# A change to a kernel

A Trainium2 kernel in Tile. Each change is traced through the code before it is run; then its result is given, and at the end why.

## The inputs

From the reference program:

~~~python
D_MODEL = 1024
BATCH = 1
SEQ = 256
DEPTH = 2
D_FF = 2816
FFN_RES = 0.5
EPS = 1e-6
SSM_HEADS = 16
SSM_HEAD_DIM = 64
SSM_D = SSM_HEADS * SSM_HEAD_DIM
SSM_GROUPS = 4
SSM_STATE = 128
SSM_CONV = 4
SSM_CHUNK = 128
SSM_XBC = SSM_D + 2 * SSM_GROUPS * SSM_STATE
MLA_HEADS = 8
MLA_Q_RANK = 384
MLA_KV_RANK = 256
MLA_NOPE = 64
MLA_ROPE = 32
MLA_QK = MLA_NOPE + MLA_ROPE
MLA_V = 64
ROPE_THETA = 10000.0
SWA_Q_HEADS = 8
SWA_KV_HEADS = 2
SWA_HD = 64
SWA_WINDOW = 128
GLA_HEADS = 4
GLA_DK = 64
GLA_DV = 128
GLA_RANK = 16
GLA_TAU = 16.0
GLA_CHUNK = 64
Q_BLOCK = 128
IN_EVEN = SSM_D + SSM_XBC + SSM_HEADS + MLA_Q_RANK + MLA_KV_RANK + MLA_ROPE
OUT_EVEN = SSM_D + MLA_HEADS * MLA_V
IN_ODD = (SWA_Q_HEADS * SWA_HD + 2 * SWA_KV_HEADS * SWA_HD
          + 2 * GLA_HEADS * GLA_DK + GLA_HEADS * GLA_DV + GLA_RANK + GLA_HEADS * GLA_DV)
OUT_ODD = SWA_Q_HEADS * SWA_HD + GLA_HEADS * GLA_DV
N_EVEN = (DEPTH + 1) // 2
N_ODD = DEPTH // 2
_first_inputs = setup_inputs
~~~

The reference program's inputs, by name, type and shape:

~~~text
x: float32 [1, 256, 1024]
positions: int32 [1, 256]
pre_norm: float32 [2, 1024]
pre_w_gate: float32 [2, 1024, 2816]
pre_w_up: float32 [2, 1024, 2816]
pre_w_down: float32 [2, 2816, 1024]
mix_norm: float32 [2, 1024]
post_norm: float32 [2, 1024]
post_w_gate: float32 [2, 1024, 2816]
post_w_up: float32 [2, 1024, 2816]
post_w_down: float32 [2, 2816, 1024]
e_w_in: float32 [1, 1024, 3760]
e_conv_w: float32 [1, 4, 2048]
e_conv_b: float32 [1, 2048]
e_dt_bias: float32 [1, 16]
e_a_log: float32 [1, 16]
e_d_skip: float32 [1, 16]
e_ssm_norm: float32 [1, 1024]
e_q_a_norm: float32 [1, 384]
e_w_q_b: float32 [1, 384, 768]
e_kv_a_norm: float32 [1, 256]
e_w_kv_b: float32 [1, 256, 1024]
e_q_norm: float32 [1, 96]
e_k_norm: float32 [1, 96]
e_w_out: float32 [1, 1536, 1024]
o_w_in: float32 [1, 1024, 2320]
o_q_norm: float32 [1, 64]
o_k_norm: float32 [1, 64]
o_sinks: float32 [1, 8]
o_w_gate_b: float32 [1, 16, 256]
o_gate_bias: float32 [1, 256]
o_gla_norm: float32 [1, 128]
o_w_out: float32 [1, 1024, 1024]
~~~

## The kernel

This version passes the check below. Parts that the changes do not touch are left out, as marked.

~~~python
import numpy as np
import concourse.bass as bass
import concourse.tile as tile
from concourse import mybir
dt = mybir.dt
F32 = dt.float32
F32R = dt.float32r
BF16 = dt.bfloat16
I32 = dt.int32
AF = mybir.ActivationFunctionType
ALU = mybir.AluOpType
X = mybir.AxisListType.X
P = 128
S = 256
D = 1024
KT = D // P
FF = 2816
NF = FF // P
G0 = 4
LAG = 6
TURN = 8
EPS = 1e-6
BIG = 1e30
TWO_PI = 2.0 * np.pi
LOG1P = [1.0, -0.4999990165233612, 0.3332996368408203, -0.24954134225845337, 0.1967593878507614,
         -0.15305590629577637, 0.10603651404380798, -0.056959498673677444, 0.01985144428908825,
         -0.0032440212089568377]
ROW = {}
_c = 0
for _n, _w in (("dt_bias", 16), ("a_log", 16), ("d_skip", 16), ("q_a", 384), ("kv_a", 256), ("q_rope", 32),
               ("k_rope", 32), ("inv", 16), ("swa_q", 64), ("swa_k", 64), ("sinks", 8), ("gla", 128)):
    ROW[_n] = slice(_c, _c + _w)
    _c += _w
ROW_N = _c
SQ = {n: slice(i * P, (i + 1) * P) for i, n in enumerate(("ident", "u", "u64"))}
def two_pi_parts():
    parts, rest = [], TWO_PI
    for _ in range(3):
        m, e = np.frexp(rest)
        p = float(np.ldexp(np.floor(m * 4096), e - 12))
        parts.append(p)
        rest -= p
    return parts + [rest]
class Stream:
    def __init__(self, nc, pool, flat, raw_bufs, bufs):
        self.nc, self.pool, self.flat = nc, pool, flat
# ... lines 47 to 49 left out
    def load(self, widths):
        nc = self.nc
        res = []
        for i, x in enumerate(widths):
            raw = self.pool.tile([P, x], F32, tag="raw", name=f"raw{self.n}_{i}", bufs=self.raw_bufs)
            nc.sync.dma_start(out=raw, in_=self.flat[self.off:self.off + P * x].rearrange("(p w) -> p w", w=x))
# ... lines 56 to 62 stand in the diff
        return res
class Net:
    def __init__(self, tc, edge, big, sb, wp, ps, args):
        self.tc, self.nc = tc, tc.nc
        self.edge, self.big, self.sb, self.ps, self.args = edge, big, sb, ps, args
        self.st = Stream(self.nc, wp, args["w"], 4, 8)
# ... lines 69 to 72 left out
    def blk(self, shape, name, dtype=F32, grp="b"):
        size = int(np.prod(shape[1:])) * 4
        tag, bufs = next((t, n) for t, m, n in self.POOLS[grp] if size <= m)
        return self.big.tile(shape, dtype, tag=tag, name=f"{name}_{self.uid()}", bufs=bufs)
    def small(self, shape, name, dtype=F32, bufs=1):
        return self.sb.tile(shape, dtype, tag="s_" + name, name=f"{name}_{self.uid()}", bufs=bufs)
    def bank(self, shape, name):
        return self.ps.tile(shape, F32, tag="ps", name=f"p_{name}_{self.uid()}", bufs=4)
    def sbank(self, shape, name, grp="b"):
        return self.ps.tile(shape, F32, tag="p" + grp, name=f"m_{name}_{self.uid()}", bufs=2)
    tbank = sbank
    def transpose(self, out, in_):
        k = in_.shape[0]
        return self.nc.tensor.transpose(out, in_, self.ident[:k, :k])
    def order(self, later, earlier):
        self.tc.add_manual_dep(later.ins, earlier.ins.name,
                               mybir.DependencyInfo(mybir.DependencyClass.NoSync, mybir.DependencyReason.DATA), reason="order")
    def in_turn(self, run):
        for a, b in zip(run, run[1:]):
            self.order(b, a)
    POOLS = {"a": (("a4", 4096, 9),), "b": (("b1", 1024, 2), ("b2", 2048, 4), ("b4", 4096, 13))}
    def constants(self):
        nc, a = self.nc, self.args
        self.sq = self.sb.tile([P, 3 * P], F32, tag="sq", name="sq", bufs=1)
        nc.gpsimd.dma_start(out=self.sq, in_=a["sq"])
        self.ident = self.sq[:, SQ["ident"]]
        self.mhalf = self.small([P, 8], "mhalf")
        nc.gpsimd.memset(self.mhalf, -0.5)
    def constants_more(self):
        nc, a = self.nc, self.args
        self.row = self.sb.tile([P, ROW_N], F32, tag="row", name="row", bufs=1)
        nc.gpsimd.dma_start(out=self.row, in_=a["row"].partition_broadcast(P))
        self.conv = self.small([P, 16, 5], "conv")
        nc.gpsimd.dma_start(out=self.conv, in_=a["conv"])
        kq = self.small([96, 2], "kq")
        nc.gpsimd.dma_start(out=kq, in_=a["kq"])
# ... lines 109 to 119 left out
        nc.scalar.copy(out=self.identb, in_=self.ident)
# ... lines 121 to 123 left out
        after = out_[:, 0]
# ... lines 125 to 136 left out
    def rope_tables(self):
# ... lines 138 to 149 left out
        for _ in range(2):
# ... lines 151 to 165 left out
        for nm, row in (("q", "q_rope"), ("k", "k_rope")):
            g = self.row[:, ROW[row]]
            cg = self.small([P, 2, 2, 16], "cg" + nm)
            sg = self.small([P, 2, 2, 16], "sg" + nm)
# ... lines 170 to 180 left out
    def split(self, hi, lo, src):
        self.nc.scalar.copy(out=hi, in_=src)
        self.nc.vector.tensor_tensor(out=lo, in0=src, in1=hi.bitcast(F32), op=ALU.subtract)
    def power(self, out, in_):
        self.pow = self.nc.gpsimd.tensor_tensor(out=out, in0=in_, in1=self.mhalf[:, :in_.shape[1]], op=ALU.pow)
# ... lines 186 to 188 left out
    def hk(hT, k):
        return hT[k // 2][:, k % 2, 0, :], hT[k // 2][:, k % 2, 1, :]
    def norm(self, x, t, g, hT):
        nc = self.nc
        ss = self.small([P, 4], "ss", bufs=2)
        junk = self.small([P, 512], "junk")
        for h in range(2):
            nc.scalar.activation(out=junk, in_=x[:, h * 512:(h + 1) * 512], func=AF.Square, scale=1.0 / 32,
                                 accum_out=ss[:, h:h + 1])
# ... lines 198 to 201 left out
        for h in range(2):
# ... lines 203 to 205 left out
            for j in range(4):
                last = self.transpose(tp[:, j, :], h_[:, h * 512 + j * P:h * 512 + (j + 1) * P])
# ... lines 208 to 213 left out
    def mm_tok(self, out, at, ks, t, w, first, last):
        mm = self.nc.tensor.matmul
        c = slice(t * P, (t + 1) * P)
        for i, k in enumerate(ks):
# ... lines 218 to 221 left out
            mm(out, al, wh, start=False, stop=False)
            mm(out, ah, wl, start=False, stop=last and i == len(ks) - 1)
    def in_tok(self, out, hT, t, w, n, per):
        for s, (hi, lo) in enumerate(w):
            ww = [(hi[:, j * n:(j + 1) * n], lo[:, j * n:(j + 1) * n]) for j in range(per)]
            self.mm_tok(out, lambda k: self.hk(hT, k), range(per * s, per * s + per), t, ww, s == 0, s == len(w) - 1)
    def in_ch(self, out, hT, w):
        mm = self.nc.tensor.matmul
        hi, lo = w
        for k in range(KT):
            cs = slice(k * P, (k + 1) * P)
            xh, xl = self.hk(hT, k)
# ... lines 234 to 246 stand in the diff
        acc = [[self.bank([P, 512], "acc") for _ in range(2)] for _ in range(2)]
        def step(k, w, t, halves=(0, 1)):
            ah, al = at(k, t)
            for h in halves:
                s = slice(h * 512, (h + 1) * 512)
                o = acc[t][h]
                first = nc.tensor.matmul(o, ah, w[0][:, s], start=k == 0, stop=False)
                nc.tensor.matmul(o, al, w[0][:, s], start=False, stop=False)
                nc.tensor.matmul(o, ah, w[1][:, s], start=False, stop=k == nk - 1)
                if t and turned and 2 * (k - nk + lag) + h >= turn:
                    self.order(first, turned.pop(0))
# ... lines 258 to 279 left out
    def ffn(self, hT, x, after):
        nc, st = self.nc, self.st
        act = [[self.blk([P, 4, S], f"act{s}{i}", F32R, grp="ab"[s == "l" and i > 1]) for i in range(6)] for s in "hl"]
        n0 = G0 * P
        wg = [s for _ in range(2) for s in st.load([2 * n0, 2 * n0])]
        wu = [s for _ in range(2) for s in st.load([2 * n0, 2 * n0])]
        for t in range(2):
            pg, pu = self.bank([P, n0], "g"), self.bank([P, n0], "u")
            self.in_tok(pg, hT, t, wg, n0, 2)
            self.in_tok(pu, hT, t, wu, n0, 2)
# ... lines 290 to 306 stand in the diff
            nc.scalar.activation(out=sg, in_=sg, func=AF.Silu)
            nc.vector.tensor_tensor(out=sg, in0=sg, in1=v[:, 1, :], op=ALU.mult)
            self.split(act[0][f // 4][:, f % 4, :], act[1][f // 4][:, f % 4, :], sg)
        def at(k, t):
# ... lines 311 to 319 stand in the diff
        for c in LOG1P[-2::-1]:
            nc.vector.scalar_tensor_tensor(out=acc, in0=acc, scalar=c, in1=e, op0=ALU.add, op1=ALU.mult)
        return acc
    def attend(self, t, pt, v, out):
        nc = self.nc
        o = self.sbank([P, 4, P], "att_o", "a")
        for j in range(4):
            for b in range(t + 1):
                for e in range(2):
                    h = 2 * j + e
                    nc.tensor.matmul(o[64 * e:64 * e + 64, j, :], v(b, h), pt(b, h), start=b == 0, stop=b == t, skip_group_check=True)
        self.split(out[0], out[1], o)
    def normalize(self, p, den):
        n, k = p.shape[1:]
# ... lines 334 to 346 stand in the diff
                nc.scalar.copy(out=pt[:, 4 * j:4 * j + 4, :], in_=tp)
        return pt
    def conv_silu(self, c, b, out):
        nc = self.nc
        cw = self.conv[:, c, :]
        v = self.small([P, S], "cv", bufs=3)
        nc.scalar.activation(out=v, in_=b, func=AF.Identity, scale=cw[:, 3:4], bias=cw[:, 4:5])
        for s in (1, 2, 3):
            nc.vector.scalar_tensor_tensor(out=v[:, s:], in0=b[:, :S - s], scalar=cw[:, 3 - s:4 - s], in1=v[:, s:],
                                           op0=ALU.mult, op1=ALU.add)
        th = self.small([P, S], "cth", bufs=2)
        self.tanh = nc.scalar.activation(out=th, in_=v, func=AF.Tanh)
        return nc.vector.scalar_tensor_tensor(out=out, in0=th, scalar=1.0, in1=v, op0=ALU.add, op1=ALU.mult)
    def apply_rope(self, out, x, t, which, nh):
        nc = self.nc
        cg, sg = self.rope[which]
        tmp = self.small([P, nh, 2, 16], f"rtmp{nh}")
        for h in range(2):
# ... lines 365 to 371 stand in the diff
        u = self.sq[:, SQ["u"]]
        w1 = [s for _ in range(2) for s in st.load([800, 800])]
        w2 = [s for _ in range(2) for s in st.load([576, 576])]
        dtv = self.small([P, 2, 16], "dtv")
        pe = self.small([P, 2, 32], "pe")
        ssn = self.small([P, 2, 4], "ssn")
# ... lines 378 to 380 left out
        for t in range(2):
            c = slice(t * P, (t + 1) * P)
            pq, pk = self.bank([P, 400], "qa"), self.bank([P, 288], "kva")
            self.in_tok(pq, hT, t, w1, 400, 2)
            self.in_tok(pk, hT, t, w2, 288, 2)
            nc.vector.tensor_tensor(out=dtv[:, t, :], in0=pq[:, :16], in1=row[:, ROW["dt_bias"]], op=ALU.add)
            junk = self.small([P, 512], "junk")
# ... lines 388 to 394 stand in the diff
            nc.vector.scalar_tensor_tensor(out=qn[:, :384], in0=pq[:, 16:], scalar=rsn[:, t, 0:1], in1=row[:, ROW["q_a"]], op0=ALU.mult, op1=ALU.mult)
            nc.vector.scalar_tensor_tensor(out=qn[:, 384:], in0=pk[:, :256], scalar=rsn[:, t, 1:2], in1=row[:, ROW["kv_a"]], op0=ALU.mult, op1=ALU.mult)
            tp = self.tbank([P, 3, P], "qaT", "a")
            for j in range(3):
                self.transpose(tp[:, j, :], qn[:, j * P:(j + 1) * P])
            self.split(qaT[0][:, :, c], qaT[1][:, :, c], tp)
            tp = self.tbank([P, 2, P], "kvT", "a")
            for j in range(2):
                self.transpose(tp[:, j, :], qn[:, (3 + j) * P:(4 + j) * P])
            self.split(kvT[:, 0, :, c], kvT[:, 1, :, c], tp)
        BC = [self.blk([P, 4, S], n) for n in ("BT", "CT")]
        def xbc(c, out):
            w = st.load([D])[0]
            b = self.bank([P, S], "xbc")
            self.in_ch(b, hT, w)
# ... lines 410 to 416 stand in the diff
        sq = self.small([P, 2, 8], "sqs")
        for t in range(2):
            qn = self.blk([P, 8, 96], "qnat", grp="a")
            qr = self.blk([P, 8, 2, 16], "qr")
            for j in range(2):
                b = self.bank([P, 4, 96], "qb")
                bf = b.rearrange("p a b -> p (a b)")
                for k in range(3):
                    self.mm_tok(bf, lambda k: (qaT[0][:, k, :], qaT[1][:, k, :]), [k], t,
                                [(wq[k][0][:, j * 384:(j + 1) * 384], wq[k][1][:, j * 384:(j + 1) * 384])], k == 0, k == 2)
                hs = slice(4 * j, 4 * j + 4)
                junk = self.small([P, 512], "junk")[:, :384].rearrange("p (a b) -> p a b", a=4)
                nc.scalar.activation(out=junk, in_=b, func=AF.Square)
# ... lines 430 to 438 stand in the diff
                    self.transpose(tp[:, i, :], qn[:, 4 * j + i, :])
                nc.scalar.copy(out=qT[t][:, 4 * j:4 * j + 4, :], in_=tp)
        xbc(12, BC[1][:, 0, :])
        wkv = st.load([D, D])
        for t in range(2):
# ... lines 444 to 446 left out
            pr = self.small([P, 1, 2, 16], "pr")
            self.apply_rope(pr, pe[:, t:t + 1, :].rearrange("p a (s d) -> p a s d", s=2), t, "k", 1)
            rk = self.small([P, 8], "rk", bufs=2)
            for j in range(2):
# ... lines 451 to 456 left out
                junk = self.small([P, 512], "junk")[:, :256].rearrange("p (a b) -> p a b", a=4)
                nc.scalar.activation(out=junk, in_=b[:, :, :64], func=AF.Square)
                nc.vector.tensor_reduce(out=rk[:, hs], in_=junk, op=ALU.add, axis=X)
                nc.scalar.copy(out=V[:, t, hs, :], in_=b[:, :, 64:])
                nc.scalar.copy(out=kn[:, hs, :64], in_=b[:, :, :64])
            nc.vector.tensor_scalar(out=rk, in0=rk, scalar1=ssn[:, t, 2:3], scalar2=1.0 / 96, op0=ALU.add, op1=ALU.mult)
            nc.vector.tensor_scalar(out=rk, in0=rk, scalar1=EPS, scalar2=None, op0=ALU.add)
            self.power(rk, rk)
            nc.vector.tensor_tensor(out=kn[:, :, :64], in0=kn[:, :, :64], in1=rk.unsqueeze(2).broadcast_to([P, 8, 64]), op=ALU.mult)
            nc.gpsimd.tensor_tensor(out=kn[:, :, 64:], in0=pr.rearrange("p a s d -> p a (s d)").broadcast_to([P, 8, 32]),
                                    in1=rk.unsqueeze(2).broadcast_to([P, 8, 32]), op=ALU.mult)
            for j in range(2):
                tp = self.tbank([96, 4, P], "kT", "a")
                for i in range(4):
# ... lines 471 to 477 stand in the diff
        nc.scalar.activation(out=ea, in_=row[:, ROW["a_log"]], func=AF.Exp)
        a = self.small([P, 32], "a")
        nc.vector.scalar_tensor_tensor(out=a.rearrange("p (t h) -> p t h", t=2), in0=dts, scalar=-1.0,
                                       in1=ea.unsqueeze(1).broadcast_to([P, 2, 16]), op0=ALU.mult, op1=ALU.mult)
        ba = self.sbank([P, 32], "acs")
        mm(ba, u, a, start=True, stop=True)
# ... lines 484 to 488 left out
        nc.scalar.copy(out=at_, in_=bt)
# ... lines 490 to 495 left out
        den = self.small([P, 2, 8], "den")
        mx = self.small([P, 2, 8], "mx")
        PT = {}
        def softmax(t):
            n = 4 >> t
            kw = P * (t + 1)
            pr = [self.blk([P, 8 // (t + 1), kw], f"p{t}", grp="a") for _ in range(t + 1)]
            for j in range(8 // n):
                b = self.sbank([P, n, kw], "sc", "a")
                for i in range(n):
                    h = n * j + i
                    for kb in range(t + 1):
                        mm(b[:, i, kb * P:(kb + 1) * P], qT[t][:, h, :], kT[kb][:, h, :], start=i == 0 and kb == 0, stop=False,
                           skip_group_check=True)
                mm(b, self.identb, self.mask[:, 2 * P - kw:].unsqueeze(1).broadcast_to([P, n, kw]), start=False, stop=True, skip_group_check=True)
                hs = slice(n * j, n * j + n)
                nc.vector.tensor_reduce(out=mx[:, t, hs], in_=b, op=ALU.max, axis=X)
                nc.vector.scalar_tensor_tensor(out=mx[:, t, hs], in0=mx[:, t, hs], scalar=-1.0, in1=sq[:, t, hs], op0=ALU.mult, op1=ALU.mult)
# ... lines 514 to 529 stand in the diff
        def decays(t):
            c = slice(t * P, (t + 1) * P)
            b = self.sbank([P, 4, P], "CB")
            for g in range(4):
                mm(b[:, g, :], BC[0][:, g, c], BC[1][:, g, c], start=True, stop=True)
            cb = self.blk([P, 4, P], "cb")
            nc.vector.tensor_tensor(out=cb, in0=b, in1=u.unsqueeze(1).broadcast_to([P, 4, P]), op=ALU.mult)
            E = [self.blk([P, 8, P], f"E{t}{j}") for j in range(2)]
            for j in range(2):
                h = 16 * t + 8 * j
                nc.gpsimd.dma_start(out=E[j], in_=rows[h:h + 8, :].partition_broadcast(P))
            for g in range(4):
                eb = E[g // 2][:, 4 * (g % 2):4 * (g % 2) + 4, :]
# ... lines 543 to 550 stand in the diff
                nc.vector.tensor_tensor(out=eb, in0=eb, in1=cb[:, g:g + 1, :].broadcast_to([P, 4, P]), op=ALU.mult)
            return E
        E0 = decays(0)
        xs = [self.blk([P, D], f"xs{t}") for t in range(2)]
        xd = [self.blk([P, D], f"xd{t}") for t in range(2)]
        def hv(a):
            return a.rearrange("p (h d) -> p h d", d=64)
        for half in range(2):
            xT = self.blk([P, 4, S], "xT")
            for i in range(4):
                xbc(4 * half + i, xT[:, i, :])
            for t in range(2):
# ... lines 563 to 565 left out
                cs = slice(512 * half, 512 * half + 512)
# ... lines 567 to 617 left out
        tp = self.tbank([P, 4, P], "Bn", "b")
        for g in range(4):
            self.transpose(tp[:, g, :], BC[0][:, g, :P])
        nc.scalar.copy(out=Bn, in_=tp)
# ... lines 622 to 643 left out
        self.proj(12, at, x, 1.0, after, lag=8, turn=9)
    def mixer1(self, hT, x, after):
        nc, st, row = self.nc, self.st, self.row
        mm = nc.tensor.matmul
# ... lines 648 to 658 left out
        qT = [qT_[:, t] for t in range(2)]
        sq = self.small([P, 2, 8], "ssq")
        rk = self.small([P, 2, 2], "srk")
        ga = self.small([P, 2, 16], "ga")
        for t in range(2):
            c = slice(t * P, (t + 1) * P)
            pk, pq = self.bank([P, 272], "kvg"), self.bank([P, 512], "q")
# ... lines 666 to 670 left out
            junk = self.small([P, 512], "junk")
# ... lines 672 to 683 left out
            nc.scalar.copy(out=kT[:, :, c], in_=tp)
            self.in_tok(pq, hT, t, w2, 512, 2)
            qn = self.blk([P, 8, 64], "sqn", grp="a")
            junk = self.small([P, 512], "junk")
            nc.scalar.activation(out=junk, in_=pq, func=AF.Square)
            nc.vector.tensor_reduce(out=sq[:, t, :], in_=junk.rearrange("p (a b) -> p a b", a=8), op=ALU.add, axis=X)
            nc.vector.tensor_scalar(out=sq[:, t, :], in0=sq[:, t, :], scalar1=64 * EPS, scalar2=None, op0=ALU.add)
            self.power(sq[:, t, :], sq[:, t, :])
            nc.vector.tensor_tensor(out=qn, in0=pq.rearrange("p (a b) -> p a b", a=8), in1=sq[:, t, :].unsqueeze(2).broadcast_to([P, 8, 64]), op=ALU.mult)
            tp = self.tbank([P, 4, P], "qT", "a")
            for j in range(4):
                self.transpose(tp[:, j, :], qn[:, 2 * j:2 * j + 2, :].rearrange("p a b -> p (a b)"))
            nc.vector.tensor_copy(out=qT[t], in_=tp)
        den = self.small([P, 2, 8], "den")
        mx = self.small([P, 2, 8], "mx")
        es = self.small([P, 2, 8], "es")
        PT = {}
        oT = [self.blk([P, 2, 4, P], f"oT{t}", F32R, grp="a") for t in range(2)]
        def scores(t):
            n = 4 >> t
            kw = P * (t + 1)
            m = 8 // (t + 1)
            pr = [self.blk([P, m, kw], f"p{t}", grp="a") for _ in range(t + 1)]
            dist = self.dist[:, 0, :] if t == 0 else self.dist[:, 1:, :].rearrange("p a b -> p (a b)")
            for jj in range(0, 8 // n, 2):
                bs = [self.sbank([P, n, kw], "sc", "a") for _ in range(2)]
                hs = lambda par, i: jj * n + 2 * i + par
                run = []
                for i in range(n):
                    for par, q in ((1, 0), (1, 1), (0, 0), (0, 1)):
                        p, c = slice(64 * par, 64 * par + 64), slice(64 * q, 64 * q + 64)
                        h = hs(par, i)
                        run.append(mm(bs[par][c, i, :], qT[t][p, h // 2, c], kT[p, h // 4, :kw], start=True, stop=True, skip_group_check=True))
                self.in_turn(run)
                for par in range(2):
                    for i in range(n):
                        h = hs(par, i)
                        o = pr[h // m][:, h % m, :]
                        nc.vector.scalar_tensor_tensor(out=o, in0=dist, scalar=-(2.0 ** -(h + 1)), in1=bs[par][:, i, :], op0=ALU.mult, op1=ALU.add)
            return pr
        def window(t, pr):
            m = 8 // (t + 1)
            for i in range(t + 1):
                nc.vector.tensor_reduce(out=mx[:, t, m * i:m * i + m], in_=pr[i], op=ALU.max, axis=X)
            nc.vector.tensor_tensor(out=mx[:, t, :], in0=mx[:, t, :], in1=row[:, ROW["sinks"]], op=ALU.max)
            nc.vector.tensor_tensor(out=es[:, t, :], in0=row[:, ROW["sinks"]], in1=mx[:, t, :], op=ALU.subtract)
            nc.scalar.activation(out=es[:, t, :], in_=es[:, t, :], func=AF.Exp)
            nc.vector.tensor_scalar(out=mx[:, t, :], in0=mx[:, t, :], scalar1=-1.0, scalar2=None, op0=ALU.mult)
            for h in range(8):
                o = pr[h // m][:, h % m, :]
                nc.scalar.activation(out=o, in_=o, func=AF.Exp, bias=mx[:, t, h:h + 1], accum_out=den[:, t, h:h + 1])
            nc.vector.tensor_tensor(out=den[:, t, :], in0=den[:, t, :], in1=es[:, t, :], op=ALU.add)
# ... lines 736 to 748 stand in the diff
        v, e, g_ = [self.blk([P, 2, 256], n) for n in ("gv", "ge", "gg")]
        nc.scalar.copy(out=v, in_=b)
        l1 = self.log1p_exp(v, e, "gl")
        nc.vector.scalar_tensor_tensor(out=g_, in0=v, scalar=0.0, in1=l1, op0=ALU.min, op1=ALU.subtract)
        nc.vector.tensor_scalar(out=g_, in0=g_, scalar1=1.0 / 16, scalar2=None, op0=ALU.mult)
        def by_ch(name):
            w = st.load([D, D])
            b = self.bank([P, 2, S], name)
            for c in range(2):
                self.in_ch(b[:, c, :], hT, w[c])
            return b
        def by_tok(put):
            w = [s for _ in range(2) for s in st.load([D, D])]
            for t in range(2):
                b = self.bank([P, 512], "tok")
                self.in_tok(b, hT, t, w, 512, 2)
                put(t, b)
        bk, bq = by_ch("gk"), by_ch("gq")
        gv_ = self.blk([P, 2, 512], "gv")
        gv = [gv_[:, t] for t in range(2)]
        by_tok(lambda t, b: nc.scalar.copy(out=gv[t], in_=b))
        n = [P, 2, 4, 64]
        b = self.sbank(n, "cum")
        for c in range(2):
            for t in range(2):
                mm(b[:, c, 2 * t:2 * t + 2, :].rearrange("p a b -> p (a b)"), g_[:, t, c * P:(c + 1) * P], u64, start=True, stop=True)
        cum, left = self.blk(n, "cum"), self.blk(n, "left")
        nc.vector.tensor_copy(out=cum, in_=b)
        nc.vector.tensor_tensor(out=left, in0=cum[:, :, :, 63:64].broadcast_to(n), in1=cum, op=ALU.subtract)
        ex = self.blk([P, 2, 2, S], "gex")
        bl = self.small([P, 2, 4], "bl")
        flat = lambda v: v.rearrange("p c a b -> p c (a b)")
        nc.scalar.activation(out=left, in_=left, func=AF.Exp)
        nc.scalar.activation(out=ex[:, 1], in_=flat(cum), func=AF.Exp, scale=-1.0)
        nc.scalar.activation(out=ex[:, 0], in_=flat(cum), func=AF.Exp)
        nc.scalar.activation(out=bl, in_=cum[:, :, :, 63], func=AF.Exp)
        kk = self.blk([P, 4, S], "gkk")
        kend, kinv = kk[:, :2], kk[:, 2:]
        qk = self.blk([P, 4, S], "gqk")
        qdec, ken = qk[:, :2], [qk[:, 2 + t] for t in range(2)]
        nc.vector.tensor_tensor(out=kend, in0=bk, in1=flat(left), op=ALU.mult)
        nc.vector.tensor_tensor(out=kinv, in0=bk, in1=ex[:, 1], op=ALU.mult)
        nc.vector.scalar_tensor_tensor(out=qdec, in0=bq, scalar=0.125, in1=ex[:, 0], op0=ALU.mult, op1=ALU.mult)
        tp = self.tbank([P, 2, 2, P], "ken")
# ... lines 793 to 795 left out
        nc.scalar.copy(out=qk[:, 2:].rearrange("p t (c k) -> p t c k", c=2), in_=tp)
        att = self.blk([P, 2, 4, P], "att")
        nc.gpsimd.memset(att, 0.0)
        bs = [self.sbank([P, 4, P], "att") for _ in range(2)]
        run = []
# ... lines 801 to 807 left out
        for par in range(2):
            for q in range(2):
                o = slice(64 * q, 64 * q + 64)
                nc.vector.copy_predicated(att.rearrange("p t (a b) l -> p (t a) b l", b=2)[o, :, par, o],
                                          u64[o, o].bitcast(I32).unsqueeze(1).broadcast_to([64, 4, 64]), bs[par][o, :, o])
        St_ = self.blk([P, 3, 2, P], "St")
        St = {ch + 1: St_[:, ch] for ch in range(3)}
        kvb = {}
        for chs in ((0, 2), (1,)):
            b = self.sbank([P, len(chs), 2, P], "kv")
            for i, ch in enumerate(chs):
                kvb[ch] = b[:, i]
                t, r = ch // 2, slice(64 * (ch % 2), 64 * (ch % 2) + 64)
                for h in range(4):
                    p = slice(64 * (h % 2), 64 * (h % 2) + 64)
                    mm(kvb[ch][p, h // 2, :], ken[t][r, 64 * h:64 * h + 64], gv[t][r, P * h:P * h + P], start=True, stop=True)
        for ch in range(3):
            if ch == 0:
                nc.scalar.copy(out=St[1], in_=kvb[0])
            else:
                for c in range(2):
                    nc.vector.scalar_tensor_tensor(out=St[ch + 1][:, c, :], in0=St[ch][:, c, :], scalar=bl[:, c, ch:ch + 1],
                                                   in1=kvb[ch][:, c, :], op0=ALU.mult, op1=ALU.add)
        gate_ = self.blk([P, 2, 512], "ggate")
        gate = [gate_[:, t] for t in range(2)]
        def put_gate(t, b):
            g = gate[t]
            nc.scalar.activation(out=g, in_=b, func=AF.Tanh, scale=0.5)
            nc.vector.scalar_tensor_tensor(out=g, in0=g, scalar=1.0, in1=b, op0=ALU.add, op1=ALU.mult)
            nc.vector.scalar_tensor_tensor(out=g.rearrange("p (h d) -> p h d", h=4), in0=g.rearrange("p (h d) -> p h d", h=4), scalar=0.5,
                                           in1=row[:, ROW["gla"]].unsqueeze(1).broadcast_to([P, 4, P]), op0=ALU.mult, op1=ALU.mult)
# ... lines 839 to 854 stand in the diff
                nc.scalar.activation(out=junk[:, :P], in_=b2[h % 2][:, h // 2, :], func=AF.Square, scale=P ** -0.5, accum_out=ss[:, h:h + 1])
            nc.vector.tensor_scalar(out=ss, in0=ss, scalar1=EPS, scalar2=None, op0=ALU.add)
            self.power(ss, ss)
            on = self.blk([P, 512], "gon")
            for h in range(4):
                s = slice(P * h, P * h + P)
                nc.vector.scalar_tensor_tensor(out=on[:, s], in0=b2[h % 2][:, h // 2, :], scalar=ss[:, h:h + 1], in1=gate[t][:, s], op0=ALU.mult, op1=ALU.mult)
            tp = self.tbank([P, 4, P], "gT", "a")
# ... lines 863 to 868 stand in the diff
        self.proj(8, at, x, 1.0, after, turn=8, lag=6)
    def run(self, out, steps):
        nc = self.nc
        x = [self.big.tile([P, D], F32, tag=f"x{t}", name=f"x{t}", bufs=1) for t in range(2)]
        nc.sync.dma_start(out=x[0], in_=self.args["x"][:P, :])
        g, hT = self.gain(steps[0][1], nc.scalar), self.new_hT()
        self.constants()
        self.norm(x[0], 0, g, hT)
        with self.tc.issue_after(self.pow.ins):
            nc.gpsimd.dma_start(out=x[1], in_=self.args["x"][P:, :])
        self.norm(x[1], 1, g, hT)
        with self.tc.issue_after(self.pow.ins):
            self.constants_more()
        for i, (what, _) in enumerate(steps):
            hT = self.step(what, hT, x, steps[i + 1][1] if i + 1 < len(steps) else None, out)
# ... lines 884 to 900 left out
def program(tc, args, out, steps=STEPS):
    with tc.tile_pool(name="edge", bufs=1) as edge, tc.tile_pool(name="big", bufs=1) as big, \
            tc.tile_pool(name="w", bufs=1) as wp, tc.tile_pool(name="sb", bufs=1) as sb, \
# ... lines 904 to 934 left out
def pack_mixer1(w_in, w_out):
    q, k, v, gq, gk, gv, ga, gr = np.split(w_in, np.cumsum([512, 128, 128, 256, 256, 512, 16]), axis=1)
# ... lines 937 to 946 left out
def layout(i, steps=STEPS):
# ... lines 948 to 965 left out
    before = (a[:, None] <= a[None, :]).astype(np.float32)
    same = (a[:, None] // 64 == a[None, :] // 64).astype(np.float32)
    sq = {"ident": np.eye(P, dtype=np.float32), "u": before, "u64": before * same}
    after = (a[None, :] > a[:, None]) * np.float32(BIG)
# ... lines 970 to 983 left out
~~~

## The check

Each version is built for the chip and then run in the instruction-level simulator with its race detector on. The run must end, and the outputs must be finite and agree with the reference within bounds. A version can fail by a data race, a semaphore race, a deadlock, NaN or inf, wrong values, a read of memory that it has not written, or a refusal by the build. The simulator fills memory that was never written with NaN and refuses most reads of bytes that still belong to an earlier tile. Tile gives a tile its slot at its first write; tiles of one tag take their slots in the order in which the code first writes them, while other ready work may be reordered; a deadlock over slots is found when the kernel is built.

## Change 1, to the kernel above

~~~diff
--- before.py
+++ after.py
@@ -56,7 +56,9 @@
             self.off += P * x
             hi = self.pool.tile([P, x], F32R, tag="wh", name=f"wh{self.n}_{i}", bufs=self.bufs)
             lo = self.pool.tile([P, x], F32R, tag="wl", name=f"wl{self.n}_{i}", bufs=self.bufs)
-            nc.scalar.copy(out=hi, in_=raw)
+            self.cast = nc.scalar.copy(out=hi, in_=raw)
+            if i == 0:
+                self.first = self.cast
             nc.vector.tensor_tensor(out=lo, in0=raw, in1=hi.bitcast(F32), op=ALU.subtract)
             res.append((hi, lo))
         self.n += 1
@@ -234,13 +236,16 @@
             mm(out, hi[:, cs], xh, start=k == 0, stop=False)
             mm(out, hi[:, cs], xl, start=False, stop=False)
             mm(out, lo[:, cs], xh, start=False, stop=k == KT - 1)
-    def in_ch2(self, out, hT, w):
+    def in_ch2(self, out, hT, w, within=None):
         mm = self.nc.tensor.matmul
         hi, lo = w
         for k in range(KT):
             cs = slice(k * P, (k + 1) * P)
-            mm(out, hi[:, cs], hT[k // 2][:, k % 2], start=k == 0, stop=k == KT - 1, skip_group_check=True)
-            mm(out[:, 0, :], lo[:, cs], self.hk(hT, k)[0], start=False, stop=k == KT - 1, skip_group_check=True)
+            first = mm(out, hi[:, cs], hT[k // 2][:, k % 2], start=k == 0, stop=k == KT - 1, skip_group_check=True)
+            run = [first] + within() if k == 0 and within else []
+            second = mm(out[:, 0, :], lo[:, cs], self.hk(hT, k)[0], start=False, stop=k == KT - 1, skip_group_check=True)
+            if run:
+                self.in_turn(run + [second])
     def proj(self, nk, at, x, scale, after, turn=TURN, lag=LAG):
         nc, st = self.nc, self.st
         after(None, 0)
@@ -290,17 +295,20 @@
             sg = self.blk([P, n0], "sg")
             nc.scalar.activation(out=sg, in_=pg, func=AF.Silu)
             nc.vector.tensor_tensor(out=sg, in0=sg, in1=pu, op=ALU.mult)
-            tp = self.tbank([P, G0, P], "ffT", "a")
-            for j in range(G0):
-                self.transpose(tp[:, j, :], sg[:, j * P:(j + 1) * P])
-            c = (slice(None), slice(0, G0), slice(t * P, (t + 1) * P))
-            self.split(act[0][0][c], act[1][0][c], tp)
+            def turn(t=t, sg=sg):
+                tp = self.tbank([P, G0, P], "ffT", "a")
+                run = [self.transpose(tp[:, j, :], sg[:, j * P:(j + 1) * P]) for j in range(G0)]
+                c = (slice(None), slice(0, G0), slice(t * P, (t + 1) * P))
+                self.split(act[0][0][c], act[1][0][c], tp)
+                return run
+            if t == 0:
+                turn()
         for f in range(G0, NF):
             w = st.load([D, D])
             v = self.blk([P, 2, S], "sg")
             for j in range(2):
                 b = self.bank([P, 2, S], "gu"[j])
-                self.in_ch2(b, hT, w[j])
+                self.in_ch2(b, hT, w[j], turn if (f, j) == (G0 + 1, 0) else None)
                 nc.scalar.copy(out=v[:, j, :], in_=b[:, 1, :])
                 nc.vector.tensor_tensor(out=v[:, j, :], in0=v[:, j, :], in1=b[:, 0, :], op=ALU.add)
             sg = v[:, 0, :]
@@ -311,9 +319,11 @@
             c = slice(t * P, (t + 1) * P)
             return act[0][k // 4][:, k % 4, c], act[1][k // 4][:, k % 4, c]
         self.proj(NF, at, x, 0.5, after)
-    def log1p_exp(self, v, e, name):
+    def log1p_exp(self, v, e, name, behind=None):
         nc = self.nc
-        nc.scalar.activation(out=e, in_=v, func=AF.Abs)
+        first = nc.scalar.activation(out=e, in_=v, func=AF.Abs)
+        if behind is not None:
+            self.order(first, behind)
         nc.scalar.activation(out=e, in_=e, func=AF.Exp, scale=-1.0)
         acc = self.blk(list(v.shape), name)
         nc.vector.tensor_scalar(out=acc, in0=e, scalar1=LOG1P[-1], scalar2=None, op0=ALU.mult)
@@ -334,13 +344,15 @@
         rden = self.small([P, n], f"rden{n}", bufs=2)
         self.nc.vector.reciprocal(out=rden, in_=den)
         self.nc.gpsimd.tensor_tensor(out=p, in0=p, in1=rden.unsqueeze(2).broadcast_to([P, n, k]), op=ALU.mult)
-    def turn_probs(self, p, n, name):
+    def turn_probs(self, p, n, name, behind=None):
         nc = self.nc
         pt = self.blk([P, 8, P], name, grp="a")
         for j in range(2):
             tp = self.tbank([P, 4, P], "pT", "a")
             for i in range(4):
-                self.transpose(tp[:, i, :], p(4 * j + i))
+                first = self.transpose(tp[:, i, :], p(4 * j + i))
+                if i == 0 and behind is not None:
+                    self.order(first, behind)
             if (n + j) % 2:
                 nc.vector.tensor_copy(out=pt[:, 4 * j:4 * j + 4, :], in_=tp)
             else:
@@ -365,7 +377,7 @@
             shape = [P, nh, 16]
             nc.gpsimd.tensor_tensor(out=out[:, :, h, :], in0=x[:, :, h, :], in1=cg[:, t, h:h + 1, :].broadcast_to(shape), op=ALU.mult)
             nc.gpsimd.tensor_tensor(out=tmp[:, :, h, :], in0=x[:, :, 1 - h, :], in1=sg[:, t, h:h + 1, :].broadcast_to(shape), op=ALU.mult)
-        nc.gpsimd.tensor_tensor(out=out, in0=out, in1=tmp, op=ALU.add)
+        return nc.gpsimd.tensor_tensor(out=out, in0=out, in1=tmp, op=ALU.add)
     def mixer0(self, hT, x, after):
         nc, st, row = self.nc, self.st, self.row
         mm = nc.tensor.matmul
@@ -388,7 +400,7 @@
             nc.scalar.activation(out=junk[:, :384], in_=pq[:, 16:], func=AF.Square, scale=384.0 ** -0.5, accum_out=ssn[:, t, 0:1])
             nc.scalar.activation(out=junk[:, :256], in_=pk[:, :256], func=AF.Square, scale=1.0 / 16, accum_out=ssn[:, t, 1:2])
             nc.scalar.copy(out=pe[:, t, :], in_=pk[:, 256:])
-            nc.scalar.activation(out=junk[:, :32], in_=pk[:, 256:], func=AF.Square, accum_out=ssn[:, t, 2:3])
+            squares = nc.scalar.activation(out=junk[:, :32], in_=pk[:, 256:], func=AF.Square, accum_out=ssn[:, t, 2:3])
             nc.vector.tensor_scalar(out=ssn[:, t, 0:2], in0=ssn[:, t, 0:2], scalar1=EPS, scalar2=None, op0=ALU.add)
             self.power(rsn[:, t, :], ssn[:, t, 0:2])
             qn = self.blk([P, 640], "qn", grp="a")
@@ -410,7 +422,9 @@
             return self.conv_silu(c, b, out)
         for i in range(4):
             xbc(8 + i, BC[0][:, i, :])
-        wq = st.load([768, 768]) + st.load([768])
+        wq = st.load([768, 768])
+        self.order(st.first, squares)
+        wq += st.load([768])
         V = self.blk([P, 2, 8, 64], "V", grp="a")
         qT = [self.blk([96, 8, P], f"qT{t}", grp="a") for t in range(2)]
         kT = [self.blk([96, 8, P], f"kT{t}", grp="a") for t in range(2)]
@@ -430,9 +444,10 @@
                 nc.vector.tensor_reduce(out=sq[:, t, hs], in_=junk, op=ALU.add, axis=X)
                 nc.scalar.copy(out=qn[:, hs, :64], in_=b[:, :, :64])
                 nc.scalar.copy(out=qr[:, hs, :, :], in_=b[:, :, 64:].rearrange("p a (s d) -> p a s d", s=2))
-            self.apply_rope(qn[:, :, 64:].rearrange("p a (s d) -> p a s d", s=2), qr, t, "q", 8)
+            roped = self.apply_rope(qn[:, :, 64:].rearrange("p a (s d) -> p a s d", s=2), qr, t, "q", 8)
             nc.vector.tensor_scalar(out=sq[:, t, :], in0=sq[:, t, :], scalar1=96 * EPS, scalar2=None, op0=ALU.add)
             self.power(sq[:, t, :], sq[:, t, :])
+            self.order(self.pow, roped)
             for j in range(2):
                 tp = self.tbank([96, 4, P], "qT", "a")
                 for i in range(4):
@@ -471,7 +486,7 @@
                     self.transpose(tp[:, i, :], kn[:, 4 * j + i, :])
                 nc.scalar.activation(out=kT[t][:, 4 * j:4 * j + 4, :], in_=tp, func=AF.Copy, scale=self.kgain)
         e = self.small([P, 2, 16], "dte")
-        l1 = self.log1p_exp(dtv, e, "dtl")
+        l1 = self.log1p_exp(dtv, e, "dtl", squares)
         dts = self.edge.tile([P, 2, 16], F32, tag="dts", name="dts", bufs=1)
         nc.vector.scalar_tensor_tensor(out=dts, in0=dtv, scalar=0.0, in1=l1, op0=ALU.max, op1=ALU.add)
         ea = self.small([P, 16], "ea")
@@ -514,16 +529,18 @@
                 for i in range(n):
                     h = n * j + i
                     m = 8 // (t + 1)
-                    nc.scalar.activation(out=pr[h // m][:, h % m, :], in_=b[:, i, :], func=AF.Exp, scale=sq[:, t, h:h + 1],
-                                         bias=mx[:, t, h:h + 1], accum_out=den[:, t, h:h + 1])
+                    self.exp = nc.scalar.activation(out=pr[h // m][:, h % m, :], in_=b[:, i, :], func=AF.Exp, scale=sq[:, t, h:h + 1],
+                                                    bias=mx[:, t, h:h + 1], accum_out=den[:, t, h:h + 1])
                 m = 8 // (t + 1)
                 h = n * j
                 self.normalize(pr[h // m][:, h % m:h % m + n, :], den[:, t, hs])
             for kb in range(t + 1):
                 PT[t, kb] = self.turn_probs(lambda h: pr[h // m][:, h % m, kb * P:(kb + 1) * P], kb, f"pT{t}{kb}")
         oT = [self.blk([P, 2, 4, P], f"oT{t}", F32R, grp="a") for t in range(2)]
+        exps = []
         for t in range(2):
             softmax(t)
+            exps.append(self.exp)
             self.attend(t, lambda b, h: PT[t, b][:, h, :], lambda b, h: V[:, b, h, :],
                         (oT[t][:, 0], oT[t][:, 1]))
         dec = self.small([P, 16], "dec")
@@ -543,8 +560,8 @@
                 for i in range(4):
                     h = t * 16 + 4 * g + i
                     first = nc.scalar.activation(out=eb[:, i, :], in_=eb[:, i, :], func=AF.Relu, scale=-1.0, bias=acs[:, h:h + 1])
-                    if t == g == i == 0:
-                        self.order(first, self.tanh)
+                    if g == i == 0:
+                        self.order(first, exps[t])
                 nc.scalar.activation(out=eb, in_=eb, func=AF.Exp, scale=-1.0)
                 if t == 0:
                     nc.gpsimd.tensor_copy(out=dec[:, 4 * g:4 * g + 4].unsqueeze(2), in_=eb[:, :, P - 1:P])
@@ -736,13 +753,16 @@
             for j in range(2 * t + 2):
                 h, n = 4 * j // (t + 1), 4 // (t + 1)
                 self.normalize(pr[h // m][:, h % m:h % m + n, :], den[:, t, h:h + n])
+        def attention(t, pr, behind=None):
+            m = 8 // (t + 1)
             for kb in range(t + 1):
-                PT[t, kb] = self.turn_probs(lambda h: pr[h // m][:, h % m, kb * P:(kb + 1) * P], kb, f"pT{t}{kb}")
-        pr = [scores(t) for t in range(2)]
-        for t in range(2):
-            window(t, pr[t])
+                PT[t, kb] = self.turn_probs(lambda h: pr[h // m][:, h % m, kb * P:(kb + 1) * P], kb, f"pT{t}{kb}", behind)
             self.attend(t, lambda b, h: PT[t, b][:, h, :], lambda b, h: V[:, b, h // 4, :],
                         (oT[t][:, 0], oT[t][:, 1]))
+        pr = [scores(t) for t in range(2)]
+        for t in range(2):
+            window(t, pr[t])
+        attention(0, pr[0])
         b = self.sbank([P, 2, 256], "g")
         for t in range(2):
             mm(b[:, t, :], gaT[:, t * P:(t + 1) * P], self.wg, start=True, stop=True)
@@ -839,16 +859,25 @@
         by_tok(put_gate)
         yT = [self.blk([P, 2, 4, P], f"gT{t}", F32R, grp="a") for t in range(2)]
         bo = [self.sbank([P, 2, 2, P], "o") for _ in range(2)]
+        half = [slice(0, 64), slice(64, 128)]
+        run = []
+        for t in range(2):
+            for h in range(4):
+                for q in (1, 0):
+                    o = half[q]
+                    run.append(mm(bo[h % 2][o, t, h // 2, :], att[o, t, h, o], gv[t][o, P * h:P * h + P], start=True,
+                                  stop=t + q == 0, skip_group_check=True))
+        for t in range(2):
+            for i in range(2):
+                for par, q in ((1, 0), (1, 1), (0, 0), (0, 1)):
+                    ch = 2 * t + q
+                    if ch:
+                        p = half[par]
+                        run.append(mm(bo[par][half[q], t, i, :], qdec[p, i, 64 * ch:64 * ch + 64], St[ch][p, i, :], start=False,
+                                      stop=True, skip_group_check=True))
+        self.in_turn(run)
         for t in range(2):
             b2 = [b[:, t] for b in bo]
-            for h in range(4):
-                b = b2[h % 2]
-                p = slice(64 * (h % 2), 64 * (h % 2) + 64)
-                chs = [ch for ch in (2 * t, 2 * t + 1) if ch]
-                mm(b[:, h // 2, :], att[:, t, h, :], gv[t][:, P * h:P * h + P], start=True, stop=False, skip_group_check=True)
-                for ch in chs:
-                    o = slice(64 * (ch % 2), 64 * (ch % 2) + 64)
-                    mm(b[o, h // 2, :], qdec[p, h // 2, 64 * ch:64 * ch + 64], St[ch][p, h // 2, :], start=False, stop=ch == chs[-1], skip_group_check=True)
             ss = self.small([P, 4], "ssg", bufs=2)
             junk = self.small([P, 512], "junk")
             for h in range(4):
@@ -863,6 +892,7 @@
             for j in range(4):
                 self.transpose(tp[:, j, :], on[:, j * P:(j + 1) * P])
             self.split(yT[t][:, 0], yT[t][:, 1], tp)
+        attention(1, pr[1], run[-1])
         def at(k, t):
             a = oT if k < 4 else yT
             return a[t][:, 0, k % 4, :], a[t][:, 1, k % 4, :]
~~~

### Trace

1. The diff, in order.
- `Stream.load` keeps handles `self.cast` and `self.first`.
- `in_ch2` gains `within`, issued between its first two matmuls at k=0.
- `ffn` wraps the gate transposes in `turn`, run at once for t=0 and inside f=5, j=0 for t=1 (tag `pa`, act tiles 0, `sg` on tag `b2`).
- `log1p_exp` and `turn_probs` take `behind`.
- `apply_rope` returns its last add.
- `mixer0` adds NoSync orders on `squares`, `roped` and `exps[t]`.
- `mixer1` splits attention out of the window loop. t=0 stays early and t=1 goes after the GLA output.
- The GLA output matmuls are reissued: first all intra-chunk products as 64x64 blocks, then all state products, into `bo[0]` and `bo[1]` (tag `pb`).

2. `load`: `self.first` is set at i == 0. `self.order(st.first, squares)` then puts the first wq cast behind the t=1 square. Can this form a cycle? The square needs `pk`, whose weights w2 were cast earlier. `xbc(8..11)` is loaded before wq. Every edge points backwards in code order, so these edges alone, slots apart, close no cycle.

3. `in_ch2` with `within`: `run = [first] + within()`, then `second`. At f=5 the last `turn` object carries t=1 through its defaults `t=t, sg=sg`.
- `tp` is a separate tile on tag `pa`, so its transposes do not clear bits in `b`. Two live tiles do not share a bank.
- `sg` of t=1 stays live while v of f=4 is written. [P,512] fp32 is 2048 bytes, tag `b2`, 4 slots: two are held.
- act[0][0] and act[1][0] columns 128:256 are written at f=5, and `proj` reads them afterwards. Tile sees that access, so the read waits.
- `turn` needs only the t=1 gate, which does not depend on `second`.

4. `log1p_exp(..., squares)` is ordered behind a ScalarE instruction earlier in code. `self.order(self.pow, roped)` joins two GpSimd instructions in code order. `order(first, exps[t])` needs both entries: the softmax loop appends two before `E0 = decays(0)`. All names exist before use.

5. `attention(1, pr[1], run[-1])`: are there slots on tag `a4` (9)? The visible tiles live late are the two of pr[1], oT[0], yT[0], yT[1], pT10, pT11 and oT[1], which makes eight. pr[0] and pT00 end with `attention(0)`. Where `V` of `mixer1` sits is in lines left out; even there it would make nine. The transposes wait for `run[-1]`, which does not depend on attention(1). `proj` reads oT at k < 4, after attention(1) in code. No cycle is visible.

6. GLA operands. `att[o, t, h, o]` has K = 64 partitions and 64 columns, and `gv[t][o, P*h:P*h+P]` has the same partitions and 128 columns. The output is `bo[h % 2][o, t, h // 2, :]`, 64 partitions by 128. Row and column starts are 0 or 64, which is legal. Dropping the off-diagonal blocks loses nothing, because `memset(att, 0.0)` left zeros there and only [o, o] was filled.

7. Now the accumulation flags. `bo[par]` is [P,2,2,P] fp32: 512 words, 2048 bytes, exactly one bank. Its four column blocks are (t,i) = (0,0), (0,1), (1,0), (1,1). The first loop issues `start=True` for every one. Take bank 0, q=1 (partitions 64 to 127):
- t=0, h=0 starts block (0,0): bits of the bank in these two quadrants are cleared, then columns 0:128 are set.
- t=0, h=2 starts block (0,1): all bits are cleared again, then columns 128:256 are set.
- t=1, h=0 starts (1,0): only 256:384 remain set.
- t=1, h=2 starts (1,1): only 384:512 remain set.
The Trainium skill's PSUM page states that a `first_mm` matmul clears the bits, not the data, over the whole 2 KiB bank for each quadrant it writes.

8. The second loop, `start=False`. At t=0, i=0, (par,q) = (0,1), ch = 1, the output is `bo[0][64:128, 0, 0, :]`, columns 0:128. Those bits are clear, so the matmul overwrites. The intra-chunk product of chunk 1, head 0 is lost.
- t=0, i=1 goes the same way in columns 128:256.
- t=1, i=0, chunks 2 and 3: columns 256:384 are clear, so both are lost.
- t=1, i=1: columns 384:512 are set, so the addition is correct.
- Chunk 0 has no state product, so its data stays right.
Bank 1 is the same with heads 1 and 3.

9. Could another order rescue it? `self.in_turn(run)` chains all of `run`, so every start precedes every state product. PE matmuls complete in program order. The removed code issued `start=True` for one head and then its state products before the next head's start in that bank, so its bits were intact when needed. `skip_group_check=True` is on all these calls, so a group check is not what would stop the run here.

10. Does anything turn non-finite or collide first? The overwritten blocks hold finite state products, and `ss` is a sum of squares plus EPS, so the power is finite. In the first loop the row half equals the column half, so each bank quadrant sees one row tile. In the second loop the row half is par, fixed per bank. Only the change of loop swaps row tiles, for example bank 0, partitions 64:128, from row 64 (h=2, q=1) to row 0 (par=0, q=1), with other matmuls in between. That is a possibility at most.

11. Weighing: the orders, slots and deferred transposes close on the visible lines. The repeated starts in one bank lose the intra-chunk term for chunk 1 in all four heads, and for chunks 2 and 3 in heads 0 and 1, on every schedule. The per-head norm rescales the remaining vector but does not restore it, so the error in the GLA half of the projection should be large and finite. The forecast is wrong values.

Verdict before the run: it gives wrong values (chance of passing: 6 in 100).

### Result

The version failed with a data race.

~~~text
PsumBankConflict: PSUM bank conflict (core 0): PE WRITE(m_o_627_7804) and the earlier PE WRITE(m_o_627_7804) both use PSUM bank 0, partitions 64-95, and nothing orders them: the earlier instruction is PE instruction #4308 and engine PE is only synchronized with PE instructions through #4286. PSUM collision: two Tensor Engine matmuls from different row tiles (stationary operands at SBUF partitions 64 and 0, tiling mode 64x64) write the same PSUM bank quadrant (partitions 64-127 and 64-127) without ordering. The PE array runs different row tiles of one tiling mode concurrently; on trn2 this is NRT error 1004 (PSUM_COLLISION) at 4 or more fp32 columns per matmul and silently wrong sums at 1-2 columns.
Prior Instruction I-7818 :  PE Matmult out=[dt.float32@m_o_627_7804_set+33152:[[512, 64], [1, 128]]] in=[dt.float32@gv_605_7574_set+66304:[[1024, 64], [1, 128]], dt.float32@att_616_7677_set+66368:[[1024, 64], [1, 64]]] start_tensor_calc=True stop_tensor_calc=False tile_size=(64, 64) tile_position=(64, 64) 
Current Instruction I-7823 :  PE Matmult out=[dt.float32@m_o_627_7804_set+32768:[[512, 64], [1, 128]]] in=[dt.float32@St_619_7701_set:[[768, 64], [1, 128]], dt.float32@gqk_614_7667_set+64:[[1024, 64], [1, 64]]] start_tensor_calc=False stop_tensor_calc=True tile_size=(64, 64) tile_position=(0, 64) 
~~~

## Trying a fix

Step 10 saw this row-tile swap but left it a possibility. I-7818 is the intra-chunk product t=1, h=2, q=1: rows 64, `bo[0]` partitions 64-127, columns 384-511. Five matmuls on, I-7823 is the state product t=0, i=0, par=0, q=1: rows 0, same bank and partitions. `self.in_turn(run)` gives queue order only. The 64-row intra blocks set this off: their row half is q, the state products' is par. The repair must remove that mismatch; taking all 128 rows, as the passing kernel did, adds only the zeros of `att` and leaves one 64-row tile per bank. Steps 7 and 8 hold as well: the repeated starts clear bits needed later, so only the first matmul of each bank may start.

~~~diff
--- before.py
+++ after.py
@@ -864,8 +864,6 @@
         for t in range(2):
             for h in range(4):
-                for q in (1, 0):
-                    o = half[q]
-                    run.append(mm(bo[h % 2][o, t, h // 2, :], att[o, t, h, o], gv[t][o, P * h:P * h + P], start=True,
-                                  stop=t + q == 0, skip_group_check=True))
+                run.append(mm(bo[h % 2][:, t, h // 2, :], att[:, t, h, :], gv[t][:, P * h:P * h + P], start=t == 0 and h < 2,
+                              stop=False, skip_group_check=True))
         for t in range(2):
             for i in range(2):
~~~

Eight full-array products come first, with one start in each of the two banks; the other three column blocks of a bank find clear bits and overwrite. The twelve state products then add, each bank from its own row tile only. The passing kernel already followed full products with 64-row products in one bank, and `softmax` starts a bank once. The remaining risk is a second fault among the new orders or the deferred attention, which the race may have hidden. Chance of passing: 88 in 100.

The patched version passed the check.

The run confirms that the race is gone and that no fault hidden behind it fails the check; the patched version was not run on a chip. It cures the fault, giving up the 64x64 split of the intra-chunk products but keeping them all ahead of the state products. The start flags changed in the same edit, so no run tests them alone. "The repair must remove that mismatch" is too strong: a real wait of PE between the two row tiles would also do. "Only the first matmul of each bank may start" fits the full-row products; with the 64x64 split, the first product into each 64-partition half of a bank could start, since a start clears bits only in the quadrants it writes.

## Why change 1 failed

The rule, in the message and the Trainium skill's PSUM page: different row tiles of one tiling mode must not write one bank and quadrant unordered, and software has to synchronize them. Before the change, `att[:, t, h, :]` took all 128 rows and the state products kept one row half per bank, so no two row tiles of one tiling mode met there. The hazard is real on trn2; whether this pair overlaps, with other matmuls issued between, was not run.

The trace in hindsight. Step 10 found the very place and then dismissed it: "with other matmuls in between. That is a possibility at most". Intervening matmuls do not order the two writes. `order` passes `DependencyClass.NoSync`, and the PSUM page leaves row tiles to software. Step 11 then ranked wrong values first, although the check meets the conflict before any output is compared.

The flag fault of steps 7 and 8 recounts correctly: chunk 1 in four heads, chunks 2 and 3 in heads 0 and 1. It follows from the PSUM page; its values were not seen in a run, because the race came first. The patched version does not have it: `start=t == 0 and h < 2` starts each bank once.

To carry over. When matmuls into a shared PSUM bank are cut to row tiles of the array, list the row tile of every write to each bank and quadrant; where it changes within one tiling mode, a NoSync order or matmuls in between are not synchronization.
